# A change to a kernel

A Trainium2 kernel in raw Bass. Each change is traced through the code before it is run; then its result is given, and at the end why.

## The inputs

From the reference program:

~~~python
D_MODEL = 1024
BATCH = 1
SEQ = 256
DEPTH = 4
N_MIXERS = 3
HEAD_DIM = 64
RMS_EPS = 1e-6
NSA_HEADS = 16
NSA_GROUPS = 4
NSA_REP = NSA_HEADS // NSA_GROUPS
NSA_KV = NSA_GROUPS * HEAD_DIM
CMP_BLOCK = 32
CMP_STRIDE = 16
CMP_HIDDEN = 256
SLC_BLOCK = 64
SLC_TOPK = 16
WINDOW = 512
WIN_QBLOCK = 128
NSA_Q_CHUNK = 64
NSA_IN = NSA_HEADS * HEAD_DIM + 6 * NSA_KV + 3 * NSA_HEADS
NSA_SPLITS = [NSA_HEADS * HEAD_DIM + i * NSA_KV for i in range(7)]
MOBA_HEADS = 16
MOBA_BLOCK = 256
MOBA_TOPK = 3
MOBA_Q_CHUNK = 32
CONV_WIDTH = 3
D_FF = -(-8 * D_MODEL // (3 * 256)) * 256
DEPTH_2 = 2
GRID_W = 64
CTX_LEN = 256
Q_BLOCK = 128
ROPE_THETA = 10000.0
LN_EPS = 1e-5
D_FF_2 = 4 * D_MODEL
MLA_HEADS = 8
MLA_Q_RANK = 512
MLA_KV_RANK = 256
MLA_NOPE = 128
MLA_ROPE = 64
MLA_V = 128
NA_HEADS = 16
NA_HEAD_DIM = D_MODEL // NA_HEADS
NA_WIN_ROWS = 8
NA_WIN_COLS = 16
GQA_HEAD_DIM = 128
GQA_Q_HEADS = D_MODEL // GQA_HEAD_DIM
GQA_KV_HEADS = GQA_Q_HEADS // 4
def setup_inputs(seed=0):
    out = dict(first_inputs(seed))
    for name, value in second_inputs(seed + 1).items():
        if name != "x":
            out[name + "_2"] = value
    return out
def setup_inputs(seed=0):
    import zlib
    import numpy as np
    out = dict(_drawn_inputs(seed))
    spreads = {}
    factors = {'norm_final': 3.011,
     'nsa_cmp_pos_k': 6.396,
     'mla_q_norm_2': 8.0,
     'mla_kv_norm_2': 8.0,
     'na_b_qkv_2': 8.0,
     'na_rpb_2': 8.0}
    for name, (base, spread) in spreads.items():
        noise = np.random.default_rng([zlib.crc32(name.encode()), seed]).standard_normal(out[name].shape)
        drawn = base * np.exp(spread * noise) if base else spread * noise
        out[name] = __import__('jax').numpy.asarray(drawn.astype(out[name].dtype))
    for name, factor in factors.items():
        out[name] = (out[name] * factor).astype(out[name].dtype)
    return out
~~~

## The kernel

This version passes the check below. Parts that the changes do not touch are left out, as marked.

~~~python
# ... lines 1 to 4 stand in the diff
import numpy as np
ACT = mybir.ActivationFunctionType
F32 = mybir.dt.float32
F32R = mybir.dt.float32r
AX_X = mybir.AxisListType.X
P = 128
D = 1024
S = 256
KD = D // P
HD = 64
GROUPS, REP, HEADS = 4, 4, 16
KV = GROUPS * HD
CMP_BLOCK, CMP_STRIDE = 32, 16
N_CMP = (S - CMP_BLOCK) // CMP_STRIDE + 1
CS = 16
D_FF = -(-8 * D // (3 * 256)) * 256
FT = D_FF // P
# ... lines 22 to 29 left out
ADA_CHUNKS = 6
MOD_TILES = 2 * ADA_CHUNKS * KD
LAT = slice(S, 2 * S)
CTX = slice(0, S)
ALL = slice(0, 2 * S)
TILES = 16
UC = TILES * P
HALF_FT = FT // 2
SMALL_UNIT = 2 * P + 2 * HD + KD * 3 * HEADS
PROGRAM = [("nsa", 0), ("ffn", 0), ("moba", 0), ("ffn", 1), ("conv", 0), ("ffn", 2), ("nsa", 1), ("ffn", 3),
           ("enter", 0), ("mla", 0), ("mlp", 0), ("na", 0), ("mlp", 1)]
WIDTHS = {
# ... lines 42 to 46 left out
    "mla": [UC] * 14,
    "na": [UC] * 16,
    "mlp": [UC] * 32,
# ... lines 50 to 74 stand in the diff
    ("norm_mix", 4 * KD), ("norm_ffn", 4 * KD), ("norm_final", KD), ("ada_b", MOD_TILES),
    ("ln1_g", 2 * KD), ("ln1_b", 2 * KD), ("ln2_g", 2 * KD), ("ln2_b", 2 * KD), ("q_norm", QR), ("kv_norm", KR),
    ("na_bq", KD), ("na_bk", KD), ("conv_w", 3 * KD), ("pos", 2 * 2 * CMP_BLOCK // 2), ("rms_eps", 1), ("ln_eps", 1),
    ("zero", 1), ("valid", 2), ("cmp_mask", 2 * CS), ("causal", 2 * P), ("ident", P), ("ones", P),
    ("cos", S), ("sin", S),
]:
# ... lines 81 to 122 stand in the diff
def program(nc, weights, small, x_t, c_rows, ctx_t, na_bias, na_bv, out_t):
    with ExitStack() as ctx:
        def sem(name):
# ... lines 126 to 134 stand in the diff
        hid_hi = sb("hid_hi", [P, FT * S], F32R)
        hid_lo = sb("hid_lo", [P, FT * S], F32R)
        qk = sb("qk", [P, 2 * KD, 2 * S])
        v_sb = sb("v_sb", [P, 4, D])
        pe_sb = sb("pe_sb", [P, 5, 2 * S])
        p_ring = sb("p_ring", [P, 3, 2 * S])
# ... lines 141 to 147 stand in the diff
        sums = sb("sums", [P, 4, 2])
        recip = sb("recip", [P, 4, 2])
        mod_g, mod_b = sb("mod_g", [P, KD, 2]), sb("mod_b", [P, KD, 2])
# ... lines 151 to 156 left out
        sq_sum = p_ring[:, 0, 0:S]
        rstd = p_ring[:, 2, :]
        y_acc = q_sb
        ps = ctx.enter_context(nc.psum_tensor("ps", [P, 8, 512], F32))
        BANK = {"A": 0, "D": 2}
        products = ps[:, 5:7, :].rearrange("p a (b n) -> p (a b) n", n=S)
        STAT, S0, T0, O0 = 7, 0, 3, 5
        CMP_BANK = (7, 4)
        def col(name, i=0, n=1):
# ... lines 166 to 179 stand in the diff
        recip_ready, spread_done = sem("recip_ready"), sem("spread_done")
        centered, x_mixed, x_norm = sem("centered"), sem("x_mixed"), sem("x_norm")
        normed, norm_hi, operand = sem("normed"), sem("norm_hi"), sem("operand")
        hid_f, hid_h, hid_ready = sem("hid_f"), sem("hid_h"), sem("hid_ready")
        dve_step, act_step = sem("dve_step"), sem("act_step")
        att = {n: {e: sem(f"{n}_{e}") for e in ("s_ready", "s_taken", "exp_done", "p_ready", "t_ready",
                                                "t_taken", "pv_done", "o_hi", "o_ready")}
               for n in ("nsa0", "nsa1", "moba0", "mla0", "na0")}
        nsa = [{e: sem(f"{e}{j}") for e in ("shifted", "blocks", "blocks_hi", "blocks_ready", "gelu", "gelu_ready", "cmp_scores",
                                            "cmp_shifted", "cmp_exp", "cmp_p", "cmp_t", "cmp_t_taken")}
               for j in range(2)]
        conv_hi, conv_ready = sem("conv_hi"), sem("conv_ready")
        ctx_loaded, rope_ready = sem("ctx_loaded"), sem("rope_ready")
# ... lines 193 to 212 stand in the diff
            kk = k_sb[q_rows, k_tile, 0:S]
            return dict(
# ... lines 215 to 221 left out
        def half(e):
            return slice(HD * e, HD * e + HD)
# ... lines 224 to 289 left out
        NB = 2 * 16 * GROUPS * CS
        blk_hi, blk_lo = hid_hi[:, 0:NB], hid_lo[:, 0:NB]
        kg_hi = hid_hi[:, NB:NB + 2 * GROUPS * CS]
        kg_lo = hid_lo[:, NB:NB + 2 * GROUPS * CS]
# ... lines 294 to 298 left out
        c_act = [X[:, KD // 2 * j:KD // 2 * (j + 1), CTX] for j in range(2)]
        ada_w = pe_sb[:, 1:5, :].rearrange("p (s a) n -> p s (a n)", s=2)
# ... lines 301 to 307 left out
        conv_z = v_sb[:, 0:2, :].rearrange("p a (b t) -> p (a b) t", b=4)
        def mods(layer, chunk, k, s):
            j = (layer * ADA_CHUNKS + chunk) * KD + k
            return mod[:, j, s:s + 1]
# ... lines 312 to 345 stand in the diff
                sp.wait_ge(x_final, tiles.stop)
                sp.dma_start(out[:, tiles, :], X[:, tiles, LAT]).then_inc(stored, 16)
            sp.wait_ge(stored, 32)
        @block.tensor
        def _(pe):
            cnt = Counts()
            n = dict(sq=0, tile=0, hid=0, mean=0, res=0, recip=0, unit=None, fresh=None)
# ... lines 353 to 364 stand in the diff
                weights_at(c)
                xh, xl = x
                mm(out, w_hi[:, slot, c], xh, start, False)
                mm(out, w_hi[:, slot, c], xl, False, False)
                return mm(out, w_lo[:, slot, c], xh, False, stop)
            def fm(out, slot, tile, xs, start=True, stop=True, tile_at=None):
                for k, x in enumerate(xs):
                    if tile_at:
                        tile_at(k)
                    last = fm_tile(out, slot, tile + k, x, start and k == 0, stop and k == len(xs) - 1)
                return last
            def tm(out, slot, cols, xs):
                for k, (xh, xl) in enumerate(xs):
                    c = cols(k)
                    weights_at(c)
                    mm(out, xh, w_hi[:, slot, c], k == 0, False)
                    mm(out, xl, w_hi[:, slot, c], False, False)
                    last = mm(out, xh, w_lo[:, slot, c], False, k == len(xs) - 1)
                return last
# ... lines 384 to 387 left out
            def start_product(ring, p):
                wait(pe, taken[ring], p - 1)
            def fm_unit(rings, xs, tile_at=None, each=False):
                u, made = start_unit(rings)
                T = xs[0][0].shape[-1]
                tile_at = tile_at or operand_at
                if (each or n["fresh"] is not None) and len(rings) == 2:
                    for j in range(2):
                        start_product(rings[j], made[j][1])
# ... lines 397 to 414 stand in the diff
            def sum_squares(nk, T):
                for k in range(nk):
                    pe.wait_ge(sq_ready, n["sq"] + k + 1)
                    mm(ps[:, STAT, 0:T], ones, t_ring[:, (n["sq"] + k) % 2, 0:T], k == 0, k == nk - 1).then_inc(sq_used, 1)
                n["sq"] += nk
            def sum_residual():
                n["res"] += KD
                pe.wait_ge(res_acc, n["res"])
# ... lines 423 to 433 left out
            def operand_at(k):
                if n["fresh"] is not None:
                    pe.wait_ge(operand, n["fresh"] + k + 1)
                    if n["fresh"] + k + 1 == n["tile"]:
# ... lines 438 to 449 stand in the diff
                    fm_unit("DD", src, None if i else lambda k: pe.wait_ge(tile_ready, k + 1), i == 0)
            def attention(name, before_turns=None):
# ... lines 452 to 483 left out
            WIDE = 4 * GROUPS * CS
            def wide(x, i):
                return x[:, i * GROUPS * CS:(i + 1) * GROUPS * CS].unsqueeze(1).to_broadcast([P, 4, GROUPS * CS])
            def run_nsa(j):
# ... lines 488 to 501 left out
                for kv in range(2):
                    for m in range(2):
# ... lines 504 to 527 stand in the diff
                drained()
                for b in range(2):
                    for h in range(HEADS):
# ... lines 531 to 566 left out
            def run_ffn(i):
# ... lines 568 to 571 left out
                pe.wait_ge(hid_ready, n["hid"] - FT + HALF_FT)
                def down():
                    u0, _ = unit(cnt, "")
                    begin(u0)
                    u1, [(bank, p, (ready, _))] = unit(cnt, "D")
                    start_product("D", p)
                    for h, u in enumerate((u0, u1)):
                        if h == 1:
                            begin(u1)
# ... lines 581 to 589 stand in the diff
                for k in range(KD):
                    wait(pe, sem_ready, first + k + 1)
# ... lines 592 to 622 left out
            def run_mlp(i):
# ... lines 624 to 626 left out
                hid0 = n["hid"]
                def quarter(q):
                    for _ in range(4):
                        fm_unit("AA", a)
# ... lines 631 to 638 stand in the diff
            def run_na(_):
# ... lines 640 to 657 left out
        def _(act):
            cnt = Counts()
            n = dict(sq=0, std=0, sum=0, tile=0, mean=0, centered=0, step=0, later=lambda: None)
            def step(ins):
# ... lines 662 to 676 stand in the diff
                n["later"] = lambda: None
            def next_unit(rings):
                return unit(cnt, rings)
            def drain(dst, made, rows=slice(0, P), func=None, **kw):
                bank, p, (ready, count) = made
                wait(act, ready, count)
                src = ps[rows, bank, 0:dst.free_size()]
                if len(dst.shape) == 3:
                    src = src.rearrange("p (a b) -> p a b", a=dst.shape[1])
                nc.scalar.activation(dst, src, func or ACT.Copy, **kw).then_inc(taken["A"], 1)
            def squares(nk, src, T, ready):
                for k in range(nk):
                    s_, c = ready(k)
                    wait(act, s_, c)
                    wait(act, sq_used, n["sq"] + k - 1)
                    nc.scalar.activation(t_ring[:, (n["sq"] + k) % 2, 0:T], src(k), ACT.Square).then_inc(sq_ready, 1)
# ... lines 693 to 697 left out
            def high_tiles(nk, dst, T):
                for k in range(nk):
                    act.wait_ge(normed, n["tile"] + k + 1)
                    nc.scalar.copy(dst(k), p_ring[:, k % 2, 0:T]).then_inc(norm_hi, 1)
                n["tile"] += nk
            def residual_square(made, x):
# ... lines 704 to 710 stand in the diff
            def residual_deviation():
                n["sum"] += 1
                act.wait_ge(sum_done, n["sum"])
# ... lines 714 to 774 left out
            def skip(rings, times=1):
                for _ in range(times):
                    u, _ = next_unit(rings)
                    ahead(u)
            def run_nsa(j):
# ... lines 780 to 814 left out
                nc.scalar.activation(cmp_s, cmp_s, ACT.Exp, scale=HD ** -0.5).then_inc(s["cmp_exp"], 1)
                act.wait_ge(s["cmp_t"], 1)
                for b in range(2):
                    nc.scalar.copy(v_sb[:, 2, b * 512:(b + 1) * 512], ps[:, T0 + b, :]).then_inc(s["cmp_t_taken"], 1)
                attention(f"nsa{j}")
                if j == 0:
                    act.wait_ge(c_loaded, 32)
                    for c in c_act:
                        ins = nc.scalar.activation(c, c, ACT.Silu)
                        ins.then_inc(ada_sum, 2)
                mixer_ends()
# ... lines 826 to 852 stand in the diff
                rms_operand()
                h0 = cnt.n["hid"]
                def gate_up():
# ... lines 856 to 878 stand in the diff
                    act.dma_start(X[:, :, CTX], ctx_t.rearrange("(k p) t -> p k t", p=P)).then_inc(ctx_loaded, 16)
                ahead(down())
# ... lines 881 to 888 left out
            def run_mla(_):
# ... lines 890 to 911 left out
                for h in range(MLA_H):
                    drain(k_sb[:, h, :], made[h])
# ... lines 914 to 918 left out
            def run_mlp(i):
                cols, T = (ALL, 2 * S) if i == 0 else (LAT, S)
                def quarter():
                    for _ in range(4):
# ... lines 923 to 934 stand in the diff
                step(nc.scalar.mul(scaled, scaled, HD ** -0.5))
                act.wait_ge(operand, n["tile"])
                act.dma_start(p_ring[:, 0:2, :].rearrange("p a b -> p (a b)"), na_bv).then_inc(bv_loaded, 16)
                act.wait_ge(act_step, n["step"])
                for i in range(4):
                    u, made = next_unit("AA")
                    for m in range(2):
                        drain(q_sb[:, 2 * i + m, LAT], made[m], func=ACT.Identity, scale=HD ** -0.5, bias=col("na_bq", 2 * i + m))
# ... lines 943 to 963 left out
        def _(dve):
# ... lines 965 to 971 left out
                dve.wait_ge(dve_step, n["step"])
# ... lines 973 to 986 stand in the diff
                n["later"] = lambda: None
            def next_unit(rings):
                return unit(cnt, rings)
            def skip(rings, times=1):
                for _ in range(times):
                    u, _ = next_unit(rings)
                    ahead(u)
            def ready(made):
                bank, p, (s_, c) = made
                wait(dve, s_, c)
# ... lines 997 to 1010 stand in the diff
                step(v.reciprocal(rstd[:, 0:T], rstd[:, 0:T]))
# ... lines 1012 to 1088 left out
            def scale_residual(cols):
                for k in range(KD):
                    step(v.tensor_scalar(X[:, k, cols], X[:, k, cols], ALPHA, None, ALU.mult))
            def add_square():
# ... lines 1093 to 1099 stand in the diff
                for i in range(4):
                    u, made = next_unit("DD")
                    for m in range(2):
                        bank = ready(made[m])
                        k = 2 * i + m
                        v.tensor_tensor(X[:, k, LAT], ps[:, bank, 0:S], X[:, k, LAT], ALU.add).then_inc(taken["D"], 1)
# ... lines 1106 to 1111 left out
            def gated_residual_units(layer, chunk, cols):
                sync()
                for i in range(4):
                    u, made = next_unit("DD")
                    for m in range(2):
                        bank = ready(made[m])
                        k = 2 * i + m
                        for c, s_ in HALVES if cols == ALL else [(LAT, 0)]:
                            src = ps[:, bank, c] if cols == ALL else ps[:, bank, 0:S]
                            last = v.scalar_tensor_tensor(X[:, k, c], src, mods(layer, chunk, k, s_), X[:, k, c],
# ... lines 1122 to 1169 left out
            def run_nsa(j):
# ... lines 1171 to 1248 left out
                v.tensor_tensor(p_cmp.rearrange("p (n c) -> p n c", c=32)[:, :, 0:CS], rows3,
                                cmp_sum[:, :].unsqueeze(2).to_broadcast([P, 2 * HEADS, CS]), ALU.mult).then_inc(s["cmp_p"], 1)
                attention(f"nsa{j}")
# ... lines 1252 to 1259 stand in the diff
                mixer_ends()
            def run_conv(_):
                rms_operand(lambda k: col("norm_mix", 2 * KD + k))
                d0 = cnt.n["D"]
                def product():
# ... lines 1265 to 1276 stand in the diff
                    u, made = next_unit("DD")
                    for m in range(2):
                        k = 2 * i + m
                        y = t_ring[:, k % 2, 0:S]
                        wait(dve, conv_ready, k - 1)
# ... lines 1282 to 1286 left out
                        sync()
                        step(v.scalar_tensor_tensor(y[:, 2:S], z[:, 0:S - 2], w[0], y[:, 2:S], ALU.mult, ALU.add))
# ... lines 1289 to 1295 stand in the diff
                    ahead(u)
                mixer_ends()
            def run_ffn(i):
                rms_operand(lambda k: col("norm_ffn", i * KD + k))
                h0 = cnt.n["hid"]
                def gate_up():
                    u, made = next_unit("AD")
# ... lines 1303 to 1321 stand in the diff
                def down(last=False):
                    u0, _ = next_unit("")
                    if not last:
# ... lines 1325 to 1331 stand in the diff
                        ahead(u0)
                        n["later"] = lambda: ahead(u1)
                    else:
                        ahead(u1)
# ... lines 1336 to 1342 stand in the diff
                for k in range(KD):
                    v.scalar_tensor_tensor(X[:, k, LAT], X[:, k, LAT], col("norm_final", k), ps[:, STAT, 0:S], ALU.mult, ALU.mult
                                           ).then_inc(x_final if n["last"] else x_norm, 1)
                if n["last"]:
# ... lines 1347 to 1352 stand in the diff
                for layer in range(2):
# ... lines 1354 to 1360 left out
            def rope(dst, made, done):
                turned = p_ring[:, 0, 0:S]
                bank = ready(made)
# ... lines 1364 to 1370 stand in the diff
                scale_residual(ALL)
                skip("AA", 3)
# ... lines 1373 to 1379 left out
                dve.wait_ge(taken["A"], cnt.n["A"])
# ... lines 1381 to 1392 left out
                for i, m in enumerate(made):
                    bank = ready(m)
                    tt, c = divmod(i, 2)
                    v.tensor_copy(v_sb[:, tt, 512 * c:512 * c + 512], ps[:, bank, :]).then_inc(taken["D"], 1)
# ... lines 1397 to 1400 left out
            def run_mlp(i):
# ... lines 1402 to 1411 left out
                def quarter():
                    for q in range(4):
                        u, made = next_unit("AA")
                        for m in range(2):
# ... lines 1416 to 1423 stand in the diff
                            wait(dve, hid_h, h + 1)
                            minus(mlp_lo[:, k, 0:T], y, mlp_hi[:, k, 0:T]).then_inc(hid_ready, 1)
                        ahead(u)
                        wait(dve, hid_ready, h + 1)
                    for q in range(4):
                        u, made = next_unit("DD")
                        for m in range(2):
                            bank = ready(made[m])
# ... lines 1432 to 1440 stand in the diff
                        y = y_acc[:, k, c] if i == 0 else y_acc[:, k, 0:S]
                        last = v.scalar_tensor_tensor(X[:, k, c], y, mods(i, 5, k, s_), X[:, k, c], ALU.mult, ALU.add)
# ... lines 1443 to 1455 left out
            dve.wait_ge(small_loaded, 16)
            run = dict(nsa=run_nsa, ffn=run_ffn, moba=run_moba, conv=run_conv, enter=run_enter, mla=run_mla, mlp=run_mlp, na=run_na)
# ... lines 1458 to 1481 stand in the diff
    return list(t.reshape(m, P, kt * mt * P))
def _cols(w, width):
# ... lines 1484 to 1559 left out
    for name, key in [("norm_mix", "norm_mix"), ("norm_ffn", "norm_ffn"), ("norm_final", "norm_final"), ("ada_b", "ada_b_2"),
                      ("ln1_g", "ln1_g_2"), ("ln1_b", "ln1_b_2"), ("ln2_g", "ln2_g_2"), ("ln2_b", "ln2_b_2"),
                      ("q_norm", "mla_q_norm_2"), ("kv_norm", "mla_kv_norm_2"), ("conv_w", "conv_w")]:
# ... lines 1563 to 1602 left out
    units, ada_units = _units(i), iter(_ada_units(i))
    weights = np.zeros((P, len(STREAM), UC), np.float32)
    for at, (kind, _) in enumerate(STREAM):
# ... lines 1606 to 1623 left out
~~~

## The check

Each version is built for the chip and then run in the instruction-level simulator with its race detector on. The run must end, and the outputs must be finite and agree with the reference within bounds. A version can fail by a data race, a semaphore race, a deadlock, NaN or inf, wrong values, a read of memory that it has not written, or a refusal by the build. The simulator fills memory that was never written with NaN and refuses most reads of bytes that still belong to an earlier tile. The race detector takes semaphore waits and drains, with what follows from them, as order. Queue order serves between TensorE's matmuls and transposes, except in the row-tile case below; on another engine it does not order a compute instruction's write after an earlier compute instruction's read, whatever the distance. It also counts as data races, when nothing orders them, two engines on one PSUM bank and 32-partition quadrant, reads included; two matmuls from different row tiles of one tiling mode into one bank and quadrant; and two Pool instructions in which different Q7 cores both read or both write the same 16 partitions, the cores being counted from each operand's start partition. A wait on an engine's compute instruction covers its earlier compute instructions. Most reads of SBUF or PSUM bytes last written under another tensor's name are refused, padding included.

## Change 1, to the kernel above

~~~diff
--- before.py
+++ after.py
@@ -1,4 +1,4 @@
-from contextlib import ExitStack, contextmanager
+from contextlib import ExitStack
 import concourse.bass as bass
 from concourse import mybir
 from concourse.alu_op_type import AluOpType as ALU
@@ -50,25 +50,24 @@
 }
 UNIT_WIDTHS = [w for stage, _ in PROGRAM for w in WIDTHS[stage]]
 U = len(UNIT_WIDTHS)
-ADA_AT_DOWN = (1, 3, 4, 5)
+SLOTS = 3
+ADA_GATE = [j for j in range(FT) if j % 5 != 3]
+ADA_DOWN = range(KD - 2)
 def _stream():
-    stream, u, ada = [("weights", 0), ("weights", 1)], 0, 0
-    for stage, _ in PROGRAM:
-        for j in range(len(WIDTHS[stage])):
-            if u + 2 < U:
-                stream.append(("weights", u + 2))
-            u += 1
-            if stage == "ffn" and (j < FT - 2 or j in [FT + 2 * k + 1 for k in ADA_AT_DOWN]):
+    units = [(stage, j) for stage, _ in PROGRAM for j in range(len(WIDTHS[stage]))]
+    stream, ada = [("weights", n) for n in range(SLOTS)], 0
+    for u in range(U):
+        if u + SLOTS < U:
+            stream.append(("weights", u + SLOTS))
+        if u + 1 < U:
+            stage, j = units[u + 1]
+            if stage == "ffn" and (j in ADA_GATE or j in [FT + 2 * k + 1 for k in ADA_DOWN]):
                 stream.append(("ada", ada))
                 ada += 1
     return stream, ada
 STREAM, ADA_UNITS = _stream()
 STREAM_WIDTHS = [UNIT_WIDTHS[n] if kind == "weights" else D for kind, n in STREAM]
-def repeats(keys, start, period):
-    n = 1
-    while keys[start + n * period:start + (n + 1) * period] == keys[start:start + period]:
-        n += 1
-    return n
+assert ADA_UNITS == MOD_TILES
 SMALL = {}
 _at = 0
 for _name, _width in [
@@ -81,42 +80,12 @@
     SMALL[_name] = slice(_at, _at + _width)
     _at += _width
 N_SMALL = _at
-class Num:
-    def __init__(self, c, stride=0, reg=None):
-        self.c, self.stride, self.reg = c, stride, reg
-    def __add__(self, n):
-        return Num(self.c + n, self.stride, self.reg)
-    def __sub__(self, n):
-        return self + -n
-    @property
-    def v(self):
-        return self.c if self.reg is None else self.reg * self.stride + self.c
-    @property
-    def odd(self):
-        return self.c % 2
-    @property
-    def half(self):
-        return Num(self.c // 2, self.stride // 2, self.reg)
-    def times(self, n):
-        return Num(self.c * n, self.stride * n, self.reg)
 class Counts:
     def __init__(self):
         self.n = {"unit": 0, "ada": 0, "A": 0, "D": 0, "mid": 0, "hid": 0, "relu": 2, "res": 0}
-        self.reg, self.per = None, {}
     def next(self, name):
         self.n[name] += 1
-        return Num(self.n[name] - 1, self.per.get(name, 0), self.reg)
-    def peek(self, name):
-        return Num(self.n[name], self.per.get(name, 0), self.reg)
-    @contextmanager
-    def loop(self, eng, times, **per):
-        before = dict(self.n)
-        with eng.Fori(0, times) as i:
-            self.reg, self.per = i, per
-            yield i
-            assert self.n == {k: v + per.get(k, 0) for k, v in before.items()}, (before, self.n, per)
-        self.reg, self.per = None, {}
-        self.n = {k: v + times * per.get(k, 0) for k, v in before.items()}
+        return self.n[name] - 1
 def halves(width):
     cut = -(-width // (2 * P)) * P
     return slice(0, cut), slice(cut, width)
@@ -126,9 +95,10 @@
             return ctx.enter_context(nc.semaphore(name))
         def sb(name, shape, dt=F32):
             return ctx.enter_context(nc.sbuf_tensor(name, shape, dt))
-        stage = sb("stage", [P, 2, UC])
-        w_hi = sb("w_hi", [P, 2, UC], F32R)
-        w_lo = sb("w_lo", [P, 2, UC], F32R)
+        w_hi = sb("w_hi", [P, SLOTS, UC], F32R)
+        w_lo_at = nc.sbuf_base
+        w_lo = sb("w_lo", [P, SLOTS, UC], F32R)
+        w_raw = nc.alloc_sbuf_tensor_at("w_raw", [P, SLOTS, UC], F32, offset=w_lo_at)
         X = sb("X", [P, KD, 2 * S])
         a_hi = sb("a_hi", [P, KD, 2 * S], F32R)
         a_lo = sb("a_lo", [P, KD, 2 * S], F32R)
@@ -141,7 +111,6 @@
         t_ring = sb("t_ring", [P, 2, 2 * S])
         sm = sb("sm", [P, N_SMALL])
         mod = sb("mod", [P, MOD_TILES, 2])
-        mod_sum = sb("mod_sum", [P, 2, 2])
         gate = sb("gate", [P, 2, 3 * HEADS])
         k_cmp = sb("k_cmp", [P, GROUPS, CS])
         negmax = sb("negmax", [P, 4, 2])
@@ -166,14 +135,13 @@
             return sm[:, SMALL[name].start + i:SMALL[name].start + i + n]
         ident, ones = col("ident", 0, P), col("ones", 0, P)
         small_loaded, x_loaded = sem("small_loaded"), sem("x_loaded")
-        landed = [sem("landed0"), sem("landed1")]
-        hi_split = sem("hi_split")
-        lo_split, lo_rest = sem("lo_split"), sem("lo_rest")
+        landed = [sem(f"landed{i}") for i in range(SLOTS)]
+        hi_split, lo_split = sem("hi_split"), sem("lo_split")
         unit_done = sem("unit_done")
         mid_ready = sem("mid_ready")
         taken = {r: sem(f"taken_{r}") for r in "AD"}
         c_loaded, ada_landed = sem("c_loaded"), [sem("ada_landed0"), sem("ada_landed1")]
-        ada_sum, mod_ready = sem("ada_sum"), sem("mod_ready")
+        ada_sum = sem("ada_sum")
         sq_ready, sq_used = sem("sq_ready"), sem("sq_used")
         res_sq, res_acc, sum_done = sem("res_sq"), sem("res_acc"), sem("sum_done")
         std_ready, mean_ready, mean_sum = sem("std_ready"), sem("mean_ready"), sem("mean_sum")
@@ -193,20 +161,16 @@
         bias_loaded = [sem(f"bias_loaded{i}") for i in range(4)]
         bv_loaded, stored, x_final = sem("bv_loaded"), sem("stored"), sem("x_final")
         def wait(eng, s, n):
-            if isinstance(n, Num):
-                if n.reg is not None:
-                    assert n.c > 0
-                    eng.wait_ge(s, n.v)
-                    return
-                n = n.c
             if n > 0:
                 eng.wait_ge(s, n)
+        def raw(u, c):
+            return w_raw[:, u % SLOTS, c]
         def unit(cnt, rings):
             u, made = cnt.next("unit"), []
             for j, ring in enumerate(rings):
                 p = cnt.next(ring)
                 last = j == len(rings) - 1
-                made.append((BANK[ring] + p.odd, p,
+                made.append((BANK[ring] + p % 2, p,
                              (unit_done, u + 1) if last else (mid_ready, cnt.next("mid") + 1)))
             return u, made
         def causal_item(tile, q_rows, q, k_tile, v_of, out_rows, first, last, r_of=None, cmp=None):
@@ -312,34 +276,19 @@
         block = ctx.enter_context(nc.Block())
         @block.sync
         def _(sp):
-            def load(at, i=None, period=0):
+            def load(at):
                 kind, n = STREAM[at]
-                n = Num(n, sum(k == kind for k, _ in STREAM[at:at + period]), i)
+                width = STREAM_WIDTHS[at]
+                src = weights[:, at * UC:at * UC + width]
                 if kind == "ada":
-                    slot, done = ada_w[:, n.odd, :], ada_landed[n.odd]
-                    wait(sp, ada_sum, n.times(2) + 2)
+                    wait(sp, ada_sum, 4 + 2 * (n - 1))
+                    sp.dma_start(ada_w[:, n % 2, 0:width], src).then_inc(ada_landed[n % 2], 16)
                 else:
-                    slot, done = stage[:, n.odd, :], landed[n.odd]
-                    wait(sp, lo_split, n - 1)
-                    wait(sp, lo_rest, n - 1)
-                width = STREAM_WIDTHS[at]
-                sp.dma_start(slot[:, 0:width], weights[:, bass.ds(Num(at, period, i).times(UC).v, width)]).then_inc(done, 16)
+                    wait(sp, unit_done, n - SLOTS + 1)
+                    sp.dma_start(raw(n, slice(0, width)), src).then_inc(landed[n % SLOTS], 16)
             sp.dma_start(X[:, :, LAT], x_t.rearrange("(k p) t -> p k t", p=P)).then_inc(x_loaded, 16)
-            load(0)
-            load(1)
-            keys = [(kind, n % 2, width) for (kind, n), width in zip(STREAM, STREAM_WIDTHS)]
-            at = 2
-            while at < len(STREAM):
-                period = max((2, 4), key=lambda p: (repeats(keys, at, p) - 1) * p)
-                times = repeats(keys, at, period)
-                if times > 1:
-                    with sp.Fori(0, times) as i:
-                        for r in range(period):
-                            load(at + r, i, period)
-                    at += times * period
-                else:
-                    load(at)
-                    at += 1
+            for at in range(len(STREAM)):
+                load(at)
             out = out_t.rearrange("(k p) t -> p k t", p=P)
             for h in range(2):
                 tiles = slice(h * KD // 2, (h + 1) * KD // 2)
@@ -353,12 +302,12 @@
             def mm(out, stationary, moving, start, stop):
                 return nc.tensor.matmul(out, stationary, moving, start=start, stop=stop)
             def begin(u):
-                wait(pe, lo_split, u + 1)
+                wait(pe, lo_split, 2 * u + 1)
                 n["unit"] = u
             def weights_at(c):
                 u = n["unit"]
-                if u is not None and c.stop > halves(UNIT_WIDTHS[u.c])[0].stop:
-                    wait(pe, lo_rest, u + 1)
+                if u is not None and c.stop > halves(UNIT_WIDTHS[u])[0].stop:
+                    wait(pe, lo_split, 2 * u + 2)
                     n["unit"] = None
             def fm_tile(out, slot, tile, x, start, stop):
                 c = slice(tile * P, tile * P + P)
@@ -397,18 +346,18 @@
                     for k, x in enumerate(xs):
                         tile_at(k)
                         for j, (bank, p, (ready, _)) in enumerate(made):
-                            last = fm_tile(ps[:, bank, 0:T], u.odd, j * len(xs) + k, x, k == 0, k == len(xs) - 1)
+                            last = fm_tile(ps[:, bank, 0:T], u % SLOTS, j * len(xs) + k, x, k == 0, k == len(xs) - 1)
                             if k == len(xs) - 1:
                                 last.then_inc(ready, 1)
                     return
                 for j, (bank, p, (ready, _)) in enumerate(made):
                     start_product(rings[j], p)
-                    fm(ps[:, bank, 0:T], u.odd, j * len(xs), xs, tile_at=None if j else tile_at).then_inc(ready, 1)
+                    fm(ps[:, bank, 0:T], u % SLOTS, j * len(xs), xs, tile_at=None if j else tile_at).then_inc(ready, 1)
             def tm_unit(xs_of, halves, width, ncols):
                 u, made = start_unit("D" * len(halves))
                 for (bank, p, (ready, _)), (tt, c0) in zip(made, halves):
                     start_product("D", p)
-                    tm(ps[:, bank, 0:ncols], u.odd, lambda k: slice(k * width + c0, k * width + c0 + ncols),
+                    tm(ps[:, bank, 0:ncols], u % SLOTS, lambda k: slice(k * width + c0, k * width + c0 + ncols),
                        xs_of(tt)).then_inc(ready, 1)
             def parts(hi, lo, cols=LAT):
                 return [(hi[:, k, cols], lo[:, k, cols]) for k in range(hi.shape[1])]
@@ -438,12 +387,9 @@
                         n["fresh"] = None
             def drained():
                 for r in "AD":
-                    wait(pe, taken[r], cnt.peek(r))
+                    wait(pe, taken[r], cnt.n[r])
             def pairs(rings, xs, units):
-                fm_unit(rings, xs)
-                fm_unit(rings, xs)
-                with cnt.loop(pe, units // 2 - 1, unit=2, mid=2, **{r: 2 * rings.count(r) for r in rings}):
-                    fm_unit(rings, xs)
+                for _ in range(units):
                     fm_unit(rings, xs)
             def out_units(src, tile_ready):
                 for i in range(4):
@@ -504,24 +450,24 @@
                         u, [(bank, p, (ready, _))] = start_unit("A")
                         start_product("A", p)
                         N = GROUPS * CS
-                        fm(ps[:, bank, 0:WIDE], u.odd, 0, [(wide(blk_hi, kv * 16 + l), wide(blk_lo, kv * 16 + l)) for l in range(16)]
+                        fm(ps[:, bank, 0:WIDE], u % SLOTS, 0, [(wide(blk_hi, kv * 16 + l), wide(blk_lo, kv * 16 + l)) for l in range(16)]
                            ).then_inc(ready, 1)
                 u, [(gb, gp, (g_ready, _)), (kb, kp, (k_ready, _)), (vb, vp, (v_ready, _))] = start_unit("AAD")
                 start_product("A", gp)
                 for tt in range(2):
                     c0 = 2 * P + 2 * HD
-                    last = tm(ps[:, gb, tt * 3 * HEADS:(tt + 1) * 3 * HEADS], u.odd,
+                    last = tm(ps[:, gb, tt * 3 * HEADS:(tt + 1) * 3 * HEADS], u % SLOTS,
                               lambda k: slice(c0 + k * 3 * HEADS, c0 + (k + 1) * 3 * HEADS),
                               [(a_hi[:, k, S + tt * P:S + tt * P + P], a_lo[:, k, S + tt * P:S + tt * P + P]) for k in range(KD)])
                 last.then_inc(g_ready, 1)
                 pe.wait_ge(nsa[j]["gelu_ready"], 2)
                 start_product("A", kp)
                 N = GROUPS * CS
-                fm(ps[:, kb, 0:WIDE], u.odd, 0, [(wide(kg_hi, m), wide(kg_lo, m)) for m in range(2)]
+                fm(ps[:, kb, 0:WIDE], u % SLOTS, 0, [(wide(kg_hi, m), wide(kg_lo, m)) for m in range(2)]
                    ).then_inc(k_ready, 1)
                 start_product("D", vp)
                 for g in range(GROUPS):
-                    last = tm(ps[:, vb, g * HD:(g + 1) * HD], u.odd, lambda m: slice(2 * P + m * HD, 2 * P + (m + 1) * HD),
+                    last = tm(ps[:, vb, g * HD:(g + 1) * HD], u % SLOTS, lambda m: slice(2 * P + m * HD, 2 * P + (m + 1) * HD),
                               [(vg_hi[:, (m * GROUPS + g) * P:(m * GROUPS + g + 1) * P],
                                 vg_lo[:, (m * GROUPS + g) * P:(m * GROUPS + g + 1) * P]) for m in range(2)])
                 last.then_inc(v_ready, 1)
@@ -581,9 +527,8 @@
                             pe.wait_ge(hid_ready, n["hid"])
                         xs = [(hid_hi[:, f * S:(f + 1) * S], hid_lo[:, f * S:(f + 1) * S])
                               for f in range(h * HALF_FT, (h + 1) * HALF_FT)]
-                        fm(ps[:, bank, 0:S], u.odd, 0, xs, h == 0, h == 1).then_inc(unit_done, 1)
-                with cnt.loop(pe, 4, unit=4, D=2):
-                    down()
+                        fm(ps[:, bank, 0:S], u % SLOTS, 0, xs, h == 0, h == 1).then_inc(unit_done, 1)
+                for _ in range(KD):
                     down()
                 sum_residual()
             def layer_mean(T, cols, sem_ready, first):
@@ -631,8 +576,8 @@
                     for i in range(4):
                         fm_unit("DD", [(mlp_hi[:, k, 0:T], mlp_lo[:, k, 0:T]) for k in range(KD)],
                                 None if i else lambda k: wait(pe, hid_ready, q + k + 1))
-                with cnt.loop(pe, 4, unit=8, A=8, D=8, mid=8) as i_q:
-                    quarter(Num(hid0, KD, i_q))
+                for i in range(4):
+                    quarter(hid0 + KD * i)
                 n["hid"] += 4 * KD
                 layer_mean(T, cols, x_mixed, n["mean"])
                 n["mean"] += KD
@@ -662,15 +607,11 @@
                 ins.then_inc(act_step, 1)
                 n["step"] += 1
             def split(u):
-                if not isinstance(u, Num):
-                    u = Num(u)
-                width = UNIT_WIDTHS[u.c]
-                wait(act, landed[u.odd], (u.half + 1).times(16))
-                wait(act, unit_done, u - 1)
-                for c in halves(width):
-                    nc.scalar.copy(w_hi[:, u.odd, c], stage[:, u.odd, c]).then_inc(hi_split, 1)
+                wait(act, landed[u % SLOTS], 16 * (u // SLOTS + 1))
+                for c in halves(UNIT_WIDTHS[u]):
+                    nc.scalar.copy(w_hi[:, u % SLOTS, c], raw(u, c)).then_inc(hi_split, 1)
             def ahead(u):
-                if u.reg is not None or u.c + 2 < U:
+                if u + 2 < U:
                     split(u + 2)
             def later():
                 n["later"]()
@@ -704,7 +645,7 @@
                 r = cnt.next("res")
                 wait(act, taken["D"], made[1] + 1)
                 wait(act, res_acc, r - 1)
-                nc.scalar.activation(t_ring[:, r.odd, 0:S], x, ACT.Square).then_inc(res_sq, 1)
+                nc.scalar.activation(t_ring[:, r % 2, 0:S], x, ACT.Square).then_inc(res_sq, 1)
             def ready_sqrt():
                 act.wait_ge(act_step, n["step"])
                 step(nc.scalar.activation(spare[:, :], col("ones", 0, 1), ACT.Sqrt))
@@ -826,27 +767,21 @@
             def run_moba(_):
                 rms_operand()
                 t0 = cnt.n["A"]
-                with cnt.loop(act, 4, unit=2, A=4, mid=2):
-                    for _ in range(2):
-                        u, made = next_unit("AA")
-                        for m in range(2):
-                            t = made[m][1] - t0
-                            drain(qk[:, bass.ds(t.v, 1), 0:S].rearrange("p a t -> p (a t)"), made[m])
-                        ahead(u)
+                for _ in range(KD):
+                    u, made = next_unit("AA")
+                    for m in range(2):
+                        drain(qk[:, made[m][1] - t0, 0:S], made[m])
+                    ahead(u)
                 skip("DD", 4)
                 attention("moba0")
                 mixer_ends()
             def run_conv(_):
                 rms_operand()
-                def pair():
+                for _ in range(KD):
                     u, made = next_unit("AD")
-                    p = made[0][1]
                     wait(act, taken["D"], made[1][1] - 1)
-                    drain(p_ring[:, p.odd, 0:S], made[0])
-                    ahead(u)
-                with cnt.loop(act, 4, unit=2, A=2, D=2, mid=2):
-                    pair()
-                    pair()
+                    drain(p_ring[:, made[0][1] % 2, 0:S], made[0])
+                    ahead(u)
                 skip("DD", 4)
                 mixer_ends()
             def run_ffn(i):
@@ -856,23 +791,19 @@
                     u, made = next_unit("AD")
                     h = cnt.next("hid")
                     wait(act, taken["D"], made[1][1] - 1)
-                    drain(p_ring[:, made[0][1].odd, 0:S], made[0], func=ACT.Silu)
+                    drain(p_ring[:, made[0][1] % 2, 0:S], made[0], func=ACT.Silu)
                     ahead(u)
                     wait(act, taken["D"], made[1][1] + 1)
-                    nc.scalar.copy(hid_hi[:, bass.ds((h - h0).times(S).v, S)], t_ring[:, h.odd, 0:S]).then_inc(hid_h, 1)
-                with cnt.loop(act, FT // 2 - 1, unit=2, A=2, D=2, mid=2, hid=2):
+                    nc.scalar.copy(hid_hi[:, (h - h0) * S:(h - h0 + 1) * S], t_ring[:, h % 2, 0:S]).then_inc(hid_h, 1)
+                for _ in range(FT):
                     gate_up()
-                    gate_up()
-                gate_up()
-                gate_up()
                 d0 = cnt.n["D"]
                 def down():
                     skip("")
                     u, [made] = next_unit("D")
-                    residual_square(made, X[:, bass.ds((made[1] - d0).v, 1), LAT].rearrange("p a t -> p (a t)"))
+                    residual_square(made, X[:, made[1] - d0, LAT])
                     return u
-                with cnt.loop(act, 3, unit=4, D=2, res=2):
-                    ahead(down())
+                for _ in range(KD - 2):
                     ahead(down())
                 if i == 3:
                     act.wait_ge(ada_sum, 2 * ADA_UNITS + 4)
@@ -923,12 +854,11 @@
                         u, made = next_unit("AA")
                         for m in range(2):
                             wait(act, hid_f, cnt.next("relu") - 1)
-                            drain(p_ring[:, made[m][1].odd, 0:T], made[m], func=ACT.Relu)
+                            drain(p_ring[:, made[m][1] % 2, 0:T], made[m], func=ACT.Relu)
                         ahead(u)
                     skip("DD", 4)
-                with cnt.loop(act, 3, unit=8, A=8, D=8, mid=8, relu=8):
+                for _ in range(4):
                     quarter()
-                quarter()
                 layer_norm(cols, T, last=i == 1, next_T=2 * S, next_cols=ALL)
             def run_na(_):
                 scaled = sm[:, SMALL["na_bq"]]
@@ -973,14 +903,11 @@
             def minus(out, a, b):
                 return v.tensor_tensor(out, a, b.bitcast(F32), ALU.subtract)
             def split(u):
-                if not isinstance(u, Num):
-                    u = Num(u)
-                width = UNIT_WIDTHS[u.c]
-                c = halves(width)[0]
-                wait(dve, hi_split, u.times(2) + 1)
-                minus(w_lo[:, u.odd, c], stage[:, u.odd, c], w_hi[:, u.odd, c]).then_inc(lo_split, 1)
+                for j, c in enumerate(halves(UNIT_WIDTHS[u])):
+                    wait(dve, hi_split, 2 * u + j + 1)
+                    minus(w_lo[:, u % SLOTS, c], raw(u, c), w_hi[:, u % SLOTS, c]).then_inc(lo_split, 1)
             def ahead(u):
-                if u.reg is not None or u.c + 2 < U:
+                if u + 2 < U:
                     split(u + 2)
             def later():
                 n["later"]()
@@ -997,14 +924,11 @@
                 return bank
             def ada_tile():
                 a = cnt.next("ada")
-                wait(dve, ada_landed[a.odd], (a.half + 1).times(16))
+                wait(dve, ada_landed[a % 2], 16 * (a // 2 + 1))
                 for s_ in range(2):
-                    wait(dve, ada_sum, a.times(2) + (4 + s_))
-                    v.tensor_tensor_reduce(products, ada_w[:, a.odd, :].rearrange("p (a b) -> p a b", b=S), c_act[s_], 1.0, 0.0,
-                                           ALU.mult, ALU.add, mod_sum[:, a.odd, s_:s_ + 1]).then_inc(ada_sum, 1)
-                wait(dve, ada_sum, a.times(2) + 6)
-                v.tensor_copy(mod[:, bass.ds(a.v, 1), :], mod_sum[:, a.odd:a.odd + 1, :]).then_inc(mod_ready, 1)
-                wait(dve, mod_ready, a + 1)
+                    wait(dve, ada_sum, 2 * a + 4 + s_)
+                    v.tensor_tensor_reduce(products, ada_w[:, a % 2, :].rearrange("p (a b) -> p a b", b=S), c_act[s_], 1.0, 0.0,
+                                           ALU.mult, ALU.add, mod[:, a, s_:s_ + 1]).then_inc(ada_sum, 1)
             def reciprocal_deviation(T):
                 n["std"] += 1
                 dve.wait_ge(std_ready, n["std"])
@@ -1093,7 +1017,7 @@
                 r = cnt.next("res")
                 wait(dve, res_sq, r + 1)
                 wait(dve, res_acc, r)
-                v.tensor_tensor(sq_sum, sq_sum, t_ring[:, r.odd, 0:S], ALU.add).then_inc(res_acc, 1)
+                v.tensor_tensor(sq_sum, sq_sum, t_ring[:, r % 2, 0:S], ALU.add).then_inc(res_acc, 1)
             def mixer_ends():
                 step(v.memset(sq_sum, 0.0))
                 sync()
@@ -1252,8 +1176,7 @@
                 mixer_ends()
             def run_moba(_):
                 rms_operand(lambda k: col("norm_mix", KD + k))
-                with cnt.loop(dve, 4, unit=2, A=4, mid=2):
-                    skip("AA", 2)
+                skip("AA", KD)
                 for i in range(4):
                     values("DD", i * KV, KV)
                 attention("moba0")
@@ -1265,12 +1188,10 @@
                     u, made = next_unit("AD")
                     bank = ready(made[1])
                     wait(dve, taken["A"], made[0][1] + 1)
-                    f = made[1][1] - d0
-                    v.tensor_tensor(conv_z[:, bass.ds(f.v, 1), :].rearrange("p a t -> p (a t)"), ps[:, bank, 0:S],
-                                    p_ring[:, made[0][1].odd, 0:S], ALU.mult).then_inc(taken["D"], 1)
-                    ahead(u)
-                with cnt.loop(dve, 4, unit=2, A=2, D=2, mid=2):
-                    product()
+                    v.tensor_tensor(conv_z[:, made[1][1] - d0, :], ps[:, bank, 0:S],
+                                    p_ring[:, made[0][1] % 2, 0:S], ALU.mult).then_inc(taken["D"], 1)
+                    ahead(u)
+                for _ in range(KD):
                     product()
                 dve.wait_ge(taken["D"], cnt.n["D"])
                 for i in range(4):
@@ -1289,7 +1210,7 @@
                         sync()
                         bank = ready(made[m])
                         v.tensor_tensor(y, ps[:, bank, 0:S], y, ALU.mult).then_inc(taken["D"], 1)
-                        dve.wait_ge(taken["D"], made[m][1].c + 1)
+                        dve.wait_ge(taken["D"], made[m][1] + 1)
                         v.tensor_copy(by_hi[:, k, :], y).then_inc(conv_hi, 1)
                         dve.wait_ge(conv_hi, k + 1)
                         minus(by_lo[:, k, :], y, by_hi[:, k, :]).then_inc(conv_ready, 1)
@@ -1303,19 +1224,17 @@
                     h = cnt.next("hid")
                     wait(dve, taken["A"], made[0][1] + 1)
                     bank = ready(made[1])
-                    y = t_ring[:, h.odd, 0:S]
-                    v.tensor_tensor(y, ps[:, bank, 0:S], p_ring[:, made[0][1].odd, 0:S], ALU.mult).then_inc(taken["D"], 1)
-                    c = bass.ds((h - h0).times(S).v, S)
+                    y = t_ring[:, h % 2, 0:S]
+                    v.tensor_tensor(y, ps[:, bank, 0:S], p_ring[:, made[0][1] % 2, 0:S], ALU.mult).then_inc(taken["D"], 1)
+                    c = slice((h - h0) * S, (h - h0 + 1) * S)
                     ahead(u)
                     wait(dve, hid_h, h + 1)
                     minus(hid_lo[:, c], y, hid_hi[:, c]).then_inc(hid_ready, 1)
                     wait(dve, hid_ready, h + 1)
-                with cnt.loop(dve, FT // 2 - 1, unit=2, ada=2, A=2, D=2, mid=2, hid=2):
-                    for _ in range(2):
-                        gate_up()
+                for j in range(FT):
+                    gate_up()
+                    if j in ADA_GATE:
                         ada_tile()
-                gate_up()
-                gate_up()
                 d0 = cnt.n["D"]
                 step(v.memset(sq_sum, 0.0))
                 sync()
@@ -1325,7 +1244,7 @@
                         ahead(u0)
                     u1, [made] = next_unit("D")
                     bank = ready(made)
-                    x = X[:, (made[1] - d0).c, LAT]
+                    x = X[:, made[1] - d0, LAT]
                     v.tensor_tensor(x, ps[:, bank, 0:S], x, ALU.add).then_inc(taken["D"], 1)
                     if last:
                         add_square()
@@ -1336,7 +1255,7 @@
                         add_square()
                 for k in range(KD):
                     down(k == KD - 1)
-                    if k in ADA_AT_DOWN:
+                    if k in ADA_DOWN:
                         ada_tile()
                 residual_deviation()
             def run_enter(_):
@@ -1347,6 +1266,7 @@
                     return
                 n["norm"] += KD
                 dve.wait_ge(ctx_loaded, 16)
+                dve.wait_ge(ada_sum, 2 * ADA_UNITS + 4)
                 step(v.tensor_tensor(mod[:, :, :], mod[:, :, :], col("ada_b", 0, MOD_TILES).unsqueeze(2).to_broadcast([P, MOD_TILES, 2]),
                                      ALU.add))
                 sync()
@@ -1364,7 +1284,7 @@
                 v.tensor_tensor(turned, ps[:, bank, LAT], col("sin", 0, S), ALU.mult).then_inc(taken["D"], 1)
                 step(v.tensor_tensor(dst[:, LAT], dst[:, LAT], col("cos", 0, S), ALU.mult))
                 sync()
-                dve.wait_ge(taken["D"], made[1].c + 1)
+                dve.wait_ge(taken["D"], made[1] + 1)
                 v.tensor_tensor(dst[:, LAT], dst[:, LAT], turned, ALU.add).then_inc(rope_ready, 1)
                 dve.wait_ge(rope_ready, done)
             def run_mla(_):
@@ -1416,8 +1336,8 @@
                             wait(dve, taken["A"], made[m][1] + 1)
                             k = 2 * q + m
                             r, h = cnt.next("relu"), cnt.next("hid")
-                            y = t_ring[:, r.odd, 0:T]
-                            x = p_ring[:, made[m][1].odd, 0:T]
+                            y = t_ring[:, r % 2, 0:T]
+                            x = p_ring[:, made[m][1] % 2, 0:T]
                             v.tensor_tensor(y, x, x, ALU.mult).then_inc(hid_f, 1)
                             wait(dve, hid_f, r + 1)
                             v.tensor_copy(mlp_hi[:, k, 0:T], y).then_inc(hid_h, 1)
@@ -1432,9 +1352,8 @@
                             k = 2 * q + m
                             v.tensor_tensor(y_acc[:, k, 0:T], ps[:, bank, 0:T], y_acc[:, k, 0:T], ALU.add).then_inc(taken["D"], 1)
                         ahead(u)
-                with cnt.loop(dve, 3, unit=8, A=8, D=8, mid=8, relu=8, hid=8):
+                for _ in range(4):
                     quarter()
-                quarter()
                 dve.wait_ge(taken["D"], cnt.n["D"])
                 for k in range(KD):
                     for c, s_ in HALVES if i == 0 else [(LAT, 0)]:
@@ -1458,24 +1377,6 @@
             for at, (stage_name, arg) in enumerate(PROGRAM):
                 n["last"] = at == len(PROGRAM) - 1
                 run[stage_name](arg)
-        @block.gpsimd
-        def _(pool):
-            def split(u):
-                c = halves(UNIT_WIDTHS[u.c])[1]
-                wait(pool, hi_split, u.times(2) + 2)
-                nc.gpsimd.tensor_tensor(w_lo[:, u.odd, c], stage[:, u.odd, c], w_hi[:, u.odd, c].bitcast(F32),
-                                        ALU.subtract).then_inc(lo_rest, 1)
-            u, period = 0, 2
-            while u < U:
-                times = repeats(UNIT_WIDTHS, u, period)
-                if times > 1:
-                    with pool.Fori(0, times) as i:
-                        for r in range(period):
-                            split(Num(u + r, period, i))
-                    u += times * period
-                else:
-                    split(Num(u))
-                    u += 1
 def _tiles(w, kt, mt):
     m = w.shape[1] // (P * mt)
     t = w.reshape(kt, P, m, mt, P).transpose(2, 1, 3, 0, 4)
~~~

### Trace

1. Hunks in order.
 - Import, `SLOTS`, `ADA_GATE`, `ADA_DOWN`, `_stream`: new order of weight and ada loads. `repeats`, `Num` and `Counts.loop` go, so counts become plain ints.
 - Allocations: `stage` goes. `w_hi` and `w_lo` get 3 slots, and `w_raw` is laid over `w_lo`. `mod_sum` goes.
 - Semaphores: 3 `landed`; `lo_rest` and `mod_ready` go.
 - SP: loads unrolled, with new waits.
 - PE: `lo_split` counts by halves, `u % SLOTS`, Python loops.
 - ACT: `split` reads `raw`, loops unrolled.
 - DVE: `split` does both halves, `ada_tile` writes `mod` directly, `run_enter` gains a wait.
 - The Pool block goes.

2. Ada count. `j % 5 != 3` over 0..21 drops 3, 8, 13, 18, leaving 18. `range(KD - 2)` gives 6. So 24 per ffn, times 4 = 96, and `MOD_TILES` = 2·6·8 = 96. The assert holds. DVE consumes at the same `j` and at `k` in 0..5, in stream order.

3. Space. Before: stage, hi and lo at 2·2048·4 = 16384 bytes each, 49152 together. After: two tensors of 24576, again 49152. `mod_sum` frees a little, so there is no growth. `w_lo_at = nc.sbuf_base` is taken directly after `w_hi` and before `w_lo`. The slot sizes are large powers of two times 3, so no padding between base and `w_lo` is suggested.

4. Names on the shared bytes. The DMA writes `w_raw[slot, 0:width]`. ACT reads `raw(u, c)`, then DVE reads `raw(u, c)` and writes `w_lo` at the same `c`. PE reads only `w_lo` columns below the unit's width. Does DVE's write of half 0 spoil half 1's read? The halves are disjoint: 0:1024 and 1024:2048 for a full unit, 0:384 and 384:768 for the small one. Each byte is read under the name that last wrote it. The in-place subtraction is elementwise at equal addresses, and fp32 `tensor_tensor` has only the 1× mode per the Trainium skill's VectorE page, so no split ports disturb it. Both inputs start at partition 0.

5. Slot cycle, u = 0, 1, 2. Loads 0..2 ask for `unit_done` at most 0, so they start at once. ACT split(0) waits `landed[0]` 16, copies twice, and `hi_split` reaches 2. DVE waits 1, then 2, and `lo_split` reaches 2. PE `begin(0)` waits 1; the second half waits 2.
 Load 3 waits `unit_done` 1, i.e. unit 0 done. ACT split(3) waits `landed[0]` 32, so its write of `w_hi` slot 0 follows unit 0 through PE and DMA. In the middle, u = 50: load 50 waits 48, so units 0..47 are done, and slot 2 was unit 47's. At the end `u + SLOTS < U` and `u + 2 < U` stop both sides.

6. Can the DMA overwrite a raw second half that DVE has not split, now that SP no longer waits for DVE? `weights_at` waits `2 * u + 2` once `c.stop` passes the first half. A full `fm_unit` reaches tile 8, stop 1152 > 1024. The interleaved form meets it at k = 0, j = 1. A down unit has 11 tiles, width 1408, cut 768, and reads past it. The small unit begins at column 384, stop 432 > 384. MLA's hidden units have width UC; whether each uses its second half is in omitted lines. Tile arithmetic helps: 32 + 32 + 32 + 32 + 16 + 16 + 64 = 224 = 14·16, the rope columns and their turned copies included, which suggests full units. No printed unit leaves half 1 unread.

7. `landed` counts. Loads n and n+3 share a semaphore. Load n+3 follows unit n's completion, which follows ACT's wait on load n. Two DMAs on one semaphore are never in flight together, which is the danger the Trainium skill's DMA page names. `ada_landed`: load n waits `4 + 2 * (n - 1)` = 2n + 2, the value after tile n−2 is consumed (4 + 2(n−2) + 2). The old expression gives the same number.

8. Deadlock question. ACT used to need `unit_done` u+1 before split(u+2); it now needs unit u−1 done plus the load, which is weaker. The ada load for unit v stands after weights v+2 and needs tile n−2, which DVE consumes at an earlier unit v' < v. DVE's split there needs weights v'+2, already issued. Around the gate-to-down change, tiles at j = 20, 21 and then k = 0 keep that order. The first ada load waits for the Silu, which needs nothing later in the stream: weights up to ffn unit 2 precede it. DVE's extra half waits on an ACT copy issued immediately after the first. No cycle appears.

9. Does an ada load land in `pe_sb` while attention uses it? The first of an ffn follows a weights load that waits for `unit_done` v, so the mixer's last output unit is complete, and the attention feeding it too. Readers of the previous tile are covered by `ada_sum`.

10. `ada_tile`. Each reduce waits `2 * a + 4 + s_`: a = 0 gives 4, 5; a = 95 gives 194, 195. The end value is 196 = `2 * ADA_UNITS + 4`. This also orders successive writes of `products`. Reading `mod` in `run_enter` waits 196, replacing the removed `mod_ready` wait, and ACT's context load over `c_act` waits 196 as well. Later PE use of banks 5 and 6 follows later DVE signals.

11. Loop trips: `pairs` gives 2 + 2(units/2 − 1) = units. MoBA has 8 units and 16 tiles, matching `qk`. Conv 8; gate 22 = 20 + 2; ACT down 6 before the two left; PE down 8; quarters 4 everywhere, with hid offsets 0, 8, 16, 24. Old periods were even, so `% 2` equals `.odd`. The printed `.c` uses are rewritten; omitted lines cannot be checked.

12. Removed Pool block: its `lo_rest` had waiters in SP `load` and `weights_at`, and both are rewritten. No printed waiter of `lo_rest` or `mod_ready` remains.

13. Weighing. No fault was followed to the end. The riskiest access is the DMA into `w_raw` over `w_lo`, closed by `wait(sp, unit_done, n - SLOTS + 1)` together with PE's `2 * u + 2` wait. Residual risk lies in the hidden MLA units and the offset allocation. The forecast is a pass.

Verdict before the run: it passes the check (chance of passing: 84 in 100).

### Result

The version passed the check. It also gave the right result on a Trainium2 chip.

## Why change 1 passed

A near version deadlocked:

~~~text
DeadlockException: Deadlock detected!
simulate(): machine quiescent with 10 timeline(s) still parked — deadlock:
  Core 0: ACT waits for DVE, DVE waits for ACT.
  Core 0: ACT is stuck at I-20989 (DMACopy, kernel.py:810): ada_sum (Sem114) is 194 and must be >= 196. DVE I-28170 (ISA, kernel.py:930) would add 1, but comes 9 instructions after I-25824, where DVE is stuck; 1 more instruction would add to it.
  Core 0: DVE is stuck at I-25824 (TensorTensor, kernel.py:904): hi_split (Sem105) is 440 and must be >= 441. ACT I-20991 (TensorCopy, kernel.py:612) would add 1, but comes 1 instruction after I-20989, where ACT is stuck; 191 more instructions would add to it.
[cut]
~~~

From that version to this one:

~~~diff
--- before.py
+++ after.py
@@ -52,6 +52,6 @@
 U = len(UNIT_WIDTHS)
 SLOTS = 3
-ADA_GATE = [j for j in range(FT) if j % 4 != 3]
-ADA_DOWN = range(KD - 1)
+ADA_GATE = [j for j in range(FT) if j % 5 != 3]
+ADA_DOWN = range(KD - 2)
 def _stream():
     units = [(stage, j) for stage, _ in PROGRAM for j in range(len(WIDTHS[stage]))]
~~~

The change could most easily have deadlocked in the last ffn. ACT runs `for _ in range(KD - 2)`, six downs with their `ahead`. It then stops at `act.wait_ge(ada_sum, 2 * ADA_UNITS + 4)`, which is 196, and only afterwards splits more weights. All 96 ada tiles must therefore be consumed using splits that ACT has already made.

`ADA_DOWN = range(KD - 2)` ensures this. The last tile follows DVE's `down(5)`, and that down's splits match what ACT's six downs issued. The gate part gives 18 tiles and the down part 6: 24 per ffn, 96 in all.

The near version had 17 + 7, also 24, so `assert ADA_UNITS == MOD_TILES` held, but tile 95 came after `down(6)`. Its message fits exactly. `ada_sum` is 194 = 4 + 2·95, so one tile is missing. DVE is parked at `hi_split` >= 441, the first half of unit 220. ACT's copy for it, I-20991, stands behind the DMACopy I-20989, which awaits 196.

The kernel before the change had `ADA_AT_DOWN = (1, 3, 4, 5)`, whose last tile was also at k = 5. The deciding rule, in-order waits on each engine, shows in the code and the message. The chip result was right.

The trace in hindsight. The forecast was right. Steps 5, 7 and 10 carry the slot and counter arithmetic, and it recounts correctly: load 50 waits 48, load n of ada waits 2n + 2, and the last reduce waits 195.

The trace did not trace the decisive order. Step 8 says "No cycle appears" after testing the loads and splits, without placing ACT's wait for 196 against its remaining splits. Step 10 names that wait for the context load, and step 11 counts "ACT down 6 before the two left". The two facts were never joined to the last k of `ADA_DOWN`.

Step 6 rested on a guess about the MLA unit layout, and step 3 on the placement of `w_lo`. The pass settles both doubts for this build.

To carry over. When work such as the ada tiles is redistributed over loop trips, check the last trip that consumes it against any engine that waits for the full count before issuing what that trip needs. A matching total does not show this.
